# A change to a kernel

A Trainium2 kernel in raw Bass. Each change is traced through the code before it is run; then its result is given, and at the end why.

## The inputs

From the reference program:

~~~python
D_MODEL = 1024
BATCH = 1
SEQ = 256
DEPTH = 1
CHUNK = 64
Q_BLOCK = 128
MEM_LEN = 256
EPS = 1e-6
MLA_HEADS = 4
MLA_Q_RANK = 256
MLA_KV_RANK = 128
MLA_NOPE = 64
MLA_ROPE = 32
MLA_V = 128
ROPE_THETA = 10000.0
FOX_HEADS = 4
FOX_DIM = 64
CHK_HEADS = 4
CHK_DIM = 64
CHK_LEFT = 8
BAND = (CHK_LEFT + 1) * CHUNK
REL_MAX = 128
REL_SIZE = (CHUNK - 1) + REL_MAX + 1
A_WIDTH = MLA_HEADS * MLA_V
B_WIDTH = FOX_HEADS * FOX_DIM
C_WIDTH = CHK_HEADS * CHK_DIM
MIX_WIDTH = A_WIDTH + B_WIDTH + C_WIDTH
IN_SIZES = (MLA_Q_RANK, MLA_KV_RANK, MLA_ROPE,
            B_WIDTH, B_WIDTH, B_WIDTH, FOX_HEADS,
            C_WIDTH, C_WIDTH, C_WIDTH)
IN_WIDTH = sum(IN_SIZES)
IN_SPLIT_POINTS = tuple(int(v) for v in np.cumsum(IN_SIZES)[:-1])
CROSS_HEADS = 4
CROSS_DIM = 128
CROSS_WIDTH = CROSS_HEADS * CROSS_DIM
FFN_HIDDEN = ((-(-(8 * D_MODEL) // 3) + 255) // 256) * 256
DEPTH_2 = 2
N_EVEN = (DEPTH_2 + 1) // 2
N_ODD = DEPTH_2 // 2
GM_GROUPS = 4
GM_CH = D_MODEL // 8
def setup_inputs(seed=0):
    out = dict(first_inputs(seed))
    for name, value in second_inputs(seed + 1).items():
        if name != "x":
            out[name + "_2"] = value
    return out
def setup_inputs(seed=0):
    import zlib
    import numpy as np
    out = dict(_drawn_inputs(seed))
    spreads = {}
    factors = {'norm_cross': 8.0,
     'norm_mem': 6.01,
     'norm_mix_2': 5.898,
     'norm_ffn_2': 38.6,
     'ev_g_v_2': 41.723,
     'ev_b_s_2': 30.842,
     'ev_pool_scale_2': 22.169,
     'od_lam_q1_2': 64.0,
     'od_lam_k1_2': 64.0,
     'od_lam_q2_2': 131.375,
     'od_lam_k2_2': 7.397,
     'od_g_sub_2': 200.0,
     'final_norm_2': 22.5,
     'norm_ffn': 5.046}
    for name, (base, spread) in spreads.items():
        noise = np.random.default_rng([zlib.crc32(name.encode()), seed]).standard_normal(out[name].shape)
        drawn = base * np.exp(spread * noise) if base else spread * noise
        out[name] = jnp.asarray(drawn.astype(out[name].dtype))
    for name, factor in factors.items():
        out[name] = (out[name] * factor).astype(out[name].dtype)
    return out
~~~

## The kernel

This version passes the check below. Parts that the changes do not touch are left out, as marked.

~~~python
from contextlib import ExitStack
import numpy as np
import concourse.bass as bass
from concourse import mybir
P = 128
D = 1024
KT = D // P
T = 256
NB = T // P
EPS = 1e-6
NEG = -1e30
MLA_H, NOPE, ROPE, MLA_V = 4, 64, 32, 128
# ... lines 13 to 29 left out
AX = mybir.AxisListType.X
# ... lines 31 to 82 left out
def program(nc, d, out):
    ctx = ExitStack()
    with ctx:
# ... lines 86 to 88 left out
        def sem(name):
            if name not in sems:
                sems[name] = ctx.enter_context(nc.semaphore(name))
            return sems[name]
# ... lines 93 to 104 left out
        X = sb("X", NB * D)[:, :].rearrange("p (b n) -> p b n", b=NB)
        cols = sb("cols", NCOLS)
        ident = sb("ident", P)[:, :]
        iota = sb("iota", P)[:, :]
        MOD = sb("MOD", 96)
# ... lines 110 to 126 left out
        def bc(a, n):
            return a.unsqueeze(2).to_broadcast([a.shape[0], a.shape[1], n])
        def r3(a, n):
            return a.rearrange("p (a b) -> p a b", a=n)
# ... lines 131 to 133 left out
        one = Region()
# ... lines 135 to 138 left out
        relb = one.take(2 * 4 * T).rearrange("p (b h k) -> p b h k", b=2, h=4)
# ... lines 140 to 180 left out
        two = Region()
# ... lines 182 to 205 left out
        do = r3(three.take(2 * D), NB)
# ... lines 207 to 242 left out
        mx = r3(sb("mx", 16)[:, :], 4)
        sums = r3(sb("sums", 16)[:, :], 4)
# ... lines 245 to 251 left out
        def norm(src, dst, segs, junk=None):
            return dict(src=src, dst=dst, segs=segs, junk=junk or dst)
        whole = [(0, D)]
        NORMS = {
# ... lines 256 to 260 left out
            "cross": norm(lambda b: X[:, b, :], lambda b: HN[:, b, :], whole),
# ... lines 262 to 268 left out
            "end2": norm(lambda b: X[:, b, :], lambda b: HN[:, b, :], whole, lambda b: dqk[:, 0, b, :]),
        }
        at = 0
        for k, (name, n) in enumerate(NORMS.items()):
            n["no"], n["col"] = k, at
            at += 2 * len(n["segs"])
        assert at <= 76, at
        ss, rms, rstd = stat[:, 0:76], stat[:, 76:152], stat[:, 152:228]
        def widths(segs):
            groups = []
            for i, (lo, hi) in enumerate(segs):
                if groups and groups[-1][2] == hi - lo:
                    groups[-1][1] += 1
                else:
                    groups.append([i, i + 1, hi - lo])
            return groups
        PAIRED = (0, 2, 1, 3)
        def unit_of(kind, b, g=0):
            u = dict(kind=kind, b=b)
            if kind == "mla":
                u["qk"] = [[(mq_t[0:QK, h, b * P:(b + 1) * P], mk_t[0:QK, h, :])] for h in range(4)]
                u["v"] = lambda kb, h: mkv[:, kb, h * 192 + 64:(h + 1) * 192]
                u["scale"], u["dv"], u["mask"] = float(QK) ** -0.5, 128, chunked
                u["out"] = ymix[:, b, 0:512]
            elif kind == "fox":
                u["qk"] = []
# ... lines 295 to 301 stand in the diff
                u["v"] = lambda kb, m: pc[:, kb, PAIRED[m] * 64:(PAIRED[m] + 1) * 64]
                u["scale"], u["dv"], u["mask"] = 0.125, 64, causal
                u["out"] = ymix[:, b, 512:768]
            elif kind == "chk":
                u["qk"] = []
                for h in PAIRED:
                    q = slice(64 * (h % 2), 64 * (h % 2) + 64)
                    u["qk"].append([(cqk[q, h // 2, b * P:(b + 1) * P], cqk[q, 2 + h // 2, :])])
                u["v"] = lambda kb, m: pe_[:, kb, PAIRED[m] * 64:(PAIRED[m] + 1) * 64]
                u["scale"], u["dv"], u["mask"] = 0.125, 64, "rel"
                u["out"] = ymix[:, b, 768:1024]
            elif kind == "cross":
                u["qk"] = [[(cross_q[:, h, b * P:(b + 1) * P], cross_k[:, h, :])] for h in range(4)]
                u["v"] = lambda kb, h: cross_v[:, kb, h * P:(h + 1) * P]
                u["scale"], u["dv"], u["mask"] = float(P) ** -0.5, 128, None
                u["out"] = cross_o[:, b, :]
            else:
                u["qk"] = []
                for i in range(4):
                    h, q = 2 * g + i % 2, slice(64 * (i // 2), 64 * (i // 2) + 64)
                    u["qk"].append([(dq_t[q, h, b * P:(b + 1) * P], dk_t[q, h, :])])
                u["v"] = lambda kb, i: proj[:, kb, 2048 + (2 * g + i % 2) * P:2048 + (2 * g + i % 2 + 1) * P]
                u["scale"], u["dv"], u["mask"] = 0.125, 128, causal_3
                u["out"] = do[:, b, 2 * g * P:(2 * g + 2) * P]
            return u
        PAIRS = {"wo": ("y", 3648, 7744), "odo": ("sub", None, None)}
        PAIR_NO = {stage: i for i, stage in enumerate(PAIRS)}
        def pair_parts(stage, i):
            norm_, high_0, low_0 = PAIRS[stage]
            if i == 0 and high_0 is None:
                return None
            if i == 0:
                return r3(act_parts_r[:, high_0:high_0 + SLOT], KT), r3(act_parts_r[:, low_0:low_0 + SLOT], KT)
            return r3(parts_r[:, 0:SLOT], KT), r3(weights_low((stage, 1)), KT)
        ATT = {"self": [unit_of(k, b) for k in ("mla", "fox", "chk") for b in range(NB)],
               "cross": [unit_of("cross", b) for b in range(NB)],
               "diff": [unit_of("diff", b, g) for b in range(NB) for g in range(4)]}
        n = 0
# ... lines 340 to 345 stand in the diff
        tile_no = {}
        chunk_no = {name: i for i, name in enumerate(STREAM)}
        released = {}
        HT_PARTS = {"mix": 4, "mem": 8, "ffn": 12, "od": 16}
        def weights(name):
            s = chunk_no[name] % SLOTS
            return ring[:, s * SLOT:s * SLOT + SIZE.get(name, SLOT)]
        def weights_low(name):
            s = chunk_no[name] % SLOTS
            return ring_r[:, s * SLOT:s * SLOT + IN_PARTS_SIZE.get(name, SLOT)]
        def weights_high(name):
            buffers = start_high if name in START_PARTS else w_high
            return buffers[:, split_no[name] % 2, 0:IN_PARTS_SIZE[name]]
        def wait_weights(eng, name):
            i = chunk_no[name]
            eng.wait_ge(sem(f"arrived{i % SLOTS}"), 16 * (i // SLOTS + 1))
        def tile(name):
            return ps[:, tile_no[name] % 8, :]
        def wait_tile(eng, name):
            i = tile_no[name]
            eng.wait_ge(sem(f"filled{i % 8}"), i // 8 + 1)
            return tile(name)
        def drained(ins, name):
            ins.then_inc(sem(f"drained{tile_no[name] % 8}"), 1)
        def wait_drained(eng, name):
            i = tile_no[name]
# ... lines 372 to 397 left out
        def _(pe):
            def claim(name):
                i = len(tile_no)
                tile_no[name] = i
# ... lines 402 to 404 left out
            def publish(ins, name):
                ins.then_inc(sem(f"filled{tile_no[name] % 8}"), 1)
                return sem(f"filled{tile_no[name] % 8}"), tile_no[name] // 8 + 1
# ... lines 408 to 411 left out
            def parts(name, nk=KT):
                pe.wait_ge(sem("weights_low"), split_no[name] + 1)
                return r3(weights_high(name), nk), r3(weights_low(name), nk)
# ... lines 415 to 438 left out
            def rows(chunk, name, src, w, n, nk=KT, norm=None, ready=None):
                for b in range(NB):
                    t = claim((name, b))
                    for k in range(nk):
# ... lines 443 to 446 left out
                        mm = pe.matmul(t[:, 0:n], src[:, k, b * P:(b + 1) * P], w[:, k, :],
                                       start=(k == 0), stop=(k == nk - 1))
# ... lines 449 to 484 left out
            def fill(t, name):
                for _ in range(FILLERS.get(name, 0)):
                    pe.matmul(t[:, 0:P], ident, iota, start=True, stop=True)
            def turn(norm, nk=KT):
                for b in range(NB):
                    turn_block(norm, b, nk)
            def turn_block(norm, b, nk=KT):
                n = NORMS[norm]
                for i in range(0, nk, 4):
                    t = claim((norm, b, i))
                    if i == 0:
                        fill(t, (norm, b))
                        pe.wait_ge(sem("normed"), NB * n["no"] + b + 1)
                    for k in range(i, min(i + 4, nk)):
                        mm = pe.transpose(t[:, (k - i) * P:(k - i + 1) * P], n["dst"](b)[:, k * P:(k + 1) * P], ident)
                    publish(mm, (norm, b, i))
            def turned_block(tile_, chunk, name, w, b, js=range(2), norm=None):
                c = slice(b * P, (b + 1) * P)
                for j in js:
                    for k in range(KT):
                        if norm is not None and j == k % 4 == 0:
                            wait_drained(pe, (norm, b, k))
                        mm = pe.matmul(tile_[:, j * T + b * P:j * T + (b + 1) * P], w[:, k, j * P:(j + 1) * P], HT[:, k, c],
                                       start=(k == 0), stop=(k == KT - 1))
                if b == NB - 1 and 1 in js:
                    released[chunk] = publish(mm, name)
            def turned_by_block(norm, chunk, name):
                w = r3(weights(chunk), KT)
                parts_of = [w[:, :, i * 256:(i + 1) * 256] for i in range(2)]
                t = [claim((name, i)) for i in range(2)]
                turned_block(t[0], chunk, (name, 0), parts_of[0], 0, norm=norm)
                turned_block(t[1], chunk, (name, 1), parts_of[1], 0, [0])
                turn_block(norm, 1)
                turned_block(t[1], chunk, (name, 1), parts_of[1], 0, [1])
                turned_block(t[0], chunk, (name, 0), parts_of[0], 1, norm=norm)
                turned_block(t[1], chunk, (name, 1), parts_of[1], 1)
            def first_turn(norm):
                return lambda b, k: turn_block(norm, 0) if (b, k) == (1, 6) else None
            def turn_heads(name, src, width, heads):
                for b in range(NB):
                    for i in range(0, heads, 4):
                        t = claim((name, b, i))
                        for h in range(i, i + 4):
                            mm = pe.transpose(t[0:width, (h - i) * P:(h - i + 1) * P],
# ... lines 529 to 560 stand in the diff
                scores(units[1])
                for i, u in enumerate(units):
                    turn_probs(u)
                    if i + 2 < len(units):
                        scores(units[i + 2])
                    if i:
                        values(units[i - 1])
                values(units[-1])
            def spread(name, diag, n=8):
                pe.wait_ge(sem("diag"), SPREADS[name] + 1)
                for i in range(0, n, 4):
                    t = claim(("spread", name, i))
                    for k in range(i, i + 4):
                        mm = pe.matmul(t[:, (k - i) * P:(k - i + 1) * P], ones, diag[:, k * P:(k + 1) * P], start=True, stop=True)
                    publish(mm, ("spread", name, i))
            pe.wait_ge(sem("consts"), 48)
            pe.wait_ge(sem("made"), 3)
            turn("mix")
            for i in range(5):
                name = ("win", i)
                if i == 0:
                    wait_weights(pe, name)
                    rows(name, name, HT, r3(weights(name), KT), WIN[1], norm="mix")
                elif i in (1, 3):
                    turned_in_parts(name, 0 if i == 1 else None, start_ht)
                else:
# ... lines 587 to 611 left out
            rows_pair("wo", {(0, 0, 3): ("y", 1), (1, 1, 4): ("cross", 0)})
            wait_weights(pe, ("wcq",))
            turned_by_block("cross", ("wcq",), "wcq")
            pe.wait_ge(sem("stored"), STORED["wcq"])
            attention(ATT["cross"])
# ... lines 617 to 640 left out
            for c in range(6):
# ... lines 642 to 644 left out
                nk = 4 if c < 5 else 2
                w = parts(name, nk)
                pe.wait_ge(sem("act_ready"), (4 * c + nk) // 2)
                order = [(k, b) for k in range(nk) for b in range(NB)] if c < 5 else [(k, b) for b in range(NB) for k in range(nk)]
# ... lines 649 to 658 left out
            def experts(l):
# ... lines 660 to 698 left out
                for bank in range(8):
                    pe.wait_ge(sem(f"drained{bank}"), (len(tile_no) - 1 - bank) // 8 + 1)
# ... lines 701 to 714 left out
                for b in range(NB):
                    t = claim((f"slots_{l}", b))
                    for a in range(3):
                        mm = pe.transpose(t[:, a * P:(a + 1) * P], chosen[:, a, b, :], ident)
                    publish(mm, (f"slots_{l}", b))
                for bank in range(8):
                    pe.wait_ge(sem(f"drained{bank}"), (len(tile_no) - 1 - bank) // 8 + 1)
# ... lines 722 to 848 left out
        def _(act):
# ... lines 850 to 855 left out
            def root(name, x=None, arrived=None, between=lambda: None):
                n = NORMS[name]
                ns = len(n["segs"])
                for b in range(NB):
# ... lines 860 to 866 left out
                    for i, (lo, hi) in enumerate(n["segs"]):
                        step(act.activation(n["junk"](b)[:, lo:hi], n["src"](b)[:, lo:hi], ACT.Square, accum_out=ss[:, c + i:c + i + 1]))
                    settle()
                    for i, j, width in widths(n["segs"]):
                        ins = act.activation(rms[:, c + i:c + j], ss[:, c + i:c + j], ACT.Sqrt, bias=vec[:, 58:59] if name == "sub" else eps,
                                             scale=1.0 / width)
# ... lines 873 to 879 left out
            def gain_second(name, b, g, shift):
                t = wait_tile(act, (name, b, 4))
                for k in range(4, KT):
                    ins = act.activation(HT[:, k, b * P:(b + 1) * P], t[:, (k - 4) * P:(k - 3) * P], ACT.Identity,
                                         bias=shift[:, k:k + 1], scale=g[:, k:k + 1])
# ... lines 885 to 891 left out
            def stored(name):
                last = name_of_last[0]
                i = tile_no[last]
                act.wait_ge(sem(f"drained{i % 8}"), i // 8 + 1)
                act.sem_inc(sem("stored"), 1)
            name_of_last = [None]
            def put(dst, name, func=ACT.Copy, src=None):
                store(dst, name, func, src)
                name_of_last[0] = name
            def high_part(name):
                n = split_no[name]
                wait_weights(act, name)
                if n >= 2:
                    s, v = released[IN_PARTS[n - 2]]
                    act.wait_ge(s, v)
                dst, src = weights_high(name), weights(name)[:, 0:IN_PARTS_SIZE[name]]
                if name == ("gu", 0):
                    dst, src = r3(dst, KT)[:, :, 256:], r3(src, KT)[:, :, 256:]
                act.activation(dst, src, ACT.Copy).then_inc(sem("weights_high"), 1)
            def pair_high(stage, i, half):
                k = slice(4 * half, 4 * half + 4)
                wait_weights(act, (stage, i))
                act.activation(pair_parts(stage, i)[0][:, k], r3(weights((stage, i)), KT)[:, k], ACT.Copy).then_inc(sem(f"pair_high_{i}"), 1)
            def pair_tokens_high(stage, b):
                for i in (0, 4):
                    wait_drained(act, (PAIRS[stage][0], b, i))
                c = slice(b * P, (b + 1) * P)
                act.activation(ht_parts[0][:, :, c], HT[:, :, c], ACT.Copy).then_inc(sem("pair_ht_high"), 1)
# ... lines 920 to 932 stand in the diff
                soft(units[0])
                for i, u in enumerate(units):
                    if i + 1 < len(units):
                        soft(units[i + 1])
                    put_probs(u)
                    behind(i)
            act.wait_ge(sem("made"), 3)
            load_table(ACT.Sqrt)
            root("mix", arrived="x_loaded")
            act.wait_ge(sem("consts"), 48)
            high_part(("win", 1))
            act.wait_ge(sem("mem_loaded"), 16)
            root("mem")
            high_part(("win", 2))
            for b in range(NB):
                put(pa[:, b, :], (("win", 0), b), src=lambda t: t[:, 0:416])
            i = tile_no[(("win", 0), 1)]
            act.wait_ge(sem(f"drained{i % 8}"), i // 8 + 1)
            root("lat")
            for i in range(2):
                put(fqk[:, 2 * i:2 * i + 2].rearrange("p a t -> p (a t)"), (("win", 1), i))
            high_part(("win", 3))
            for b in range(NB):
                put(pc[:, b, :], (("win", 2), b), src=lambda t: t[:, 0:260])
            stored("pc")
            high_part(("win", 4))
            for i in range(2):
                put(cqk[:, 2 * i:2 * i + 2].rearrange("p a t -> p (a t)"), (("win", 3), i))
            high_part(("ck",))
            for b in range(NB):
                put(pe_[:, b, :], (("win", 4), b), src=lambda t: t[:, 0:256])
            stored("win")
            for b in range(NB):
                put(mq[:, b, :], ("mq", b), src=lambda t: t[:, 0:384])
            for half in range(2):
                for b in range(NB):
                    put(mkv[:, b, half * 384:(half + 1) * 384], ("mkv", half, b), src=lambda t: t[:, 0:384])
            stored("mla")
            high_part(("cv",))
            for i in range(2):
                put(cross_k[:, 2 * i:2 * i + 2].rearrange("p a t -> p (a t)"), ("ck", i))
            act.wait_ge(sem("forget_in"), 1)
            step(act.activation(fz[:, 2], fz[:, 1], ACT.Exp))
            settle()
            act.activation(fz[:, 3], fz[:, 2], ACT.Ln, bias=unit).then_inc(sem("forget_ln"), 1)
            load_table(ACT.Exp)
            for name, dst in (("mq_t", mq_t), ("mk_t", mk_t)):
                for b in range(NB):
                    put(dst[0:QK, :, b * P:(b + 1) * P], (name, b, 0), src=lambda t: r3(t[0:QK, :], 4))
                    i = tile_no[(name, b, 0)]
                    act.wait_ge(sem(f"drained{i % 8}"), i // 8 + 1)
                    act.sem_inc(sem("heads_turned"), 1)
            for b in range(NB):
                put(cross_v[:, b, :], ("cv", b))
            stored("cv")
            y = NORMS["y"]
            def y_square(u):
                i, b = u["no"] // NB, u["b"]
                lo, hi = y["segs"][i]
                wait_drained(act, ("o", u["no"]))
                c = y["col"] + 3 * b + i
                step(act.activation(HN[:, b, lo:hi], ymix[:, b, lo:hi], ACT.Square, accum_out=ss[:, c:c + 1]))
            attention(ATT["self"], lambda i: y_square(ATT["self"][i - 2]) if i >= 2 else None)
            load_table(ACT.Sqrt)
            for b in range(NB):
# ... lines 998 to 1000 left out
                step(act.activation(rms[:, c:c + 1], ss[:, c:c + 1], ACT.Sqrt, bias=eps, scale=1.0 / 512))
                act.activation(rms[:, c + 1:c + 3], ss[:, c + 1:c + 3], ACT.Sqrt, bias=eps, scale=1.0 / 256).then_inc(sem("rooted"), 1)
# ... lines 1003 to 1005 left out
            act.wait_ge(sem("normed"), NB * y["no"] + NB)
# ... lines 1007 to 1010 left out
            root("cross", "wo")
# ... lines 1012 to 1014 left out
            load_table(ACT.Exp)
            for i in range(2):
                put(cross_q[:, 2 * i:2 * i + 2].rearrange("p a t -> p (a t)"), ("wcq", i))
            stored("wcq")
            attention(ATT["cross"])
            load_table(ACT.Sqrt)
            for b in range(NB):
                put(cross_t[:, :, b * P:(b + 1) * P], ("cross_t", b, 0), src=lambda t: r3(t, 4))
                i = tile_no[("cross_t", b, 0)]
# ... lines 1024 to 1027 left out
            for i in range(FT // 2):
                if i >= 2:
                    act.wait_ge(sem("act_ready"), i - 1)
                put(silu_g[:, i % 2], (("gu", i), 0), ACT.Silu)
                t = tile_no[(("gu", i), 0)]
# ... lines 1033 to 1039 left out
            for b in range(NB):
# ... lines 1041 to 1044 left out
                step(act.activation(HN[:, b, :], X[:, b, :], ACT.Square, accum_out=ss[:, end + b:end + b + 1]))
# ... lines 1046 to 1049 left out
                act.activation(HN[:, b, :], x_rows[:, b, :], ACT.Square, accum_out=ss[:, mix + b:mix + b + 1]).then_inc(sem("end_squares"), 1)
# ... lines 1051 to 1054 left out
            def sub_squares(b):
                act.wait_ge(sem("y_ready"), 2 + b)
                for i, (lo, hi) in enumerate(sub["segs"]):
                    c = sub["col"] + 8 * b + i
                    step(act.activation(HN[:, b, lo:hi], do[:, b, lo:hi], ACT.Square, accum_out=ss[:, c:c + 1]))
            def sub_root(b):
                c = slice(sub["col"] + 8 * b, sub["col"] + 8 * b + 8)
                settle()
                act.activation(rms[:, c], ss[:, c], ACT.Sqrt, bias=vec[:, 58:59], scale=1.0 / P).then_inc(sem("rooted"), 1)
            def experts(l):
# ... lines 1065 to 1067 left out
                def put_queries(h):
                    put(pq_t[:, 2 * h:2 * h + 2].rearrange("p a t -> p (a t)"), ((("pq", l, h // 2), h % 2), 0))
                    stored(f"pq_{l}_{h}")
                def put_scores(h):
                    put(sc[:, 2 * h:2 * h + 2].rearrange("p s b n -> p (s b n)"), (f"sc_{l}", h))
# ... lines 1073 to 1102 left out
                act.activation(chosen_h[:, 2], fin_v.rearrange("p (h b) k -> p h b k", b=NB), ACT.Exp).then_inc(sem("gate_exp"), 1)
# ... lines 1104 to 1127 left out
                def expert(j, turn=None):
                    def at_(n, each=1):
                        return n if turn is None else turn * (STEP * each) + n
                    def arrived(kind, n):
                        count = 16 * (l * len(range(n % E_SLOTS, TILES, E_SLOTS)) + n // E_SLOTS + 1) if kind == "v" else \
                            16 * (l * LATE // E_SLOTS + (n - EARLY) // E_SLOTS + 1)
                        act.wait_ge(sem(f"expert_{kind}{n % E_SLOTS}_arrived"), count if turn is None else turn * (16 * STEP // E_SLOTS) + count)
# ... lines 1135 to 1153 left out
            for i in range(2):
                put(ug_t[:, 2 * i:2 * i + 2].rearrange("p a t -> p (a t)"), (("ev", 0), i), ACT.Gelu)
            for b in range(NB):
                put(vg[:, b, :], (("ev", 1), b), ACT.Gelu)
# ... lines 1158 to 1160 left out
            act.activation(bn.rearrange("p (b n) -> p b n", b=2)[:, :, 2:3], bn.rearrange("p (b n) -> p b n", b=2)[:, :, 1:2],
                           ACT.Sqrt, bias=eps).then_inc(sem("v_root"), 1)
            for b in range(NB):
                put(pl[:, b, :], (("ev", 2), b))
            put(bs_row.rearrange("p a b -> p (a b)"), ("spread", "b_s", 0))
            stored("ev")
            for i in range(0, 8, 4):
                put(diag_2[:, i * P:(i + 4) * P], ("spread", "g1_0", i))
            stored("g1_0")
            for g in range(0, 4, 2):
                put(pl_t[:, g:g + 2].rearrange("p a t -> p (a t)"), ("pool", g))
                i = tile_no[("pool", g)]
# ... lines 1173 to 1179 left out
            for i in range(6):
                for b in range(NB):
                    put(proj[:, b, i * 512:(i + 1) * 512], (("od", i), b))
# ... lines 1183 to 1186 left out
                if i == 0:
# ... lines 1188 to 1191 left out
                    act.activation(lam2, lam2, ACT.Exp).then_inc(sem("lam_exp"), 1)
            stored("od")
            for a, (name, dst) in enumerate((("dq_t", dq_t), ("dk_t", dk_t))):
                for b in range(NB):
                    for h in (0, 4):
                        put(dst[:, h:h + 4, b * P:(b + 1) * P], (name, b, h), src=lambda t: r3(t, 4))
                        i = tile_no[(name, b, h)]
                        act.wait_ge(sem(f"drained{i % 8}"), i // 8 + 1)
                        act.sem_inc(sem("heads_turned"), 1)
            for i in range(0, 8, 4):
                put(rt3.rearrange("p a n -> p (a n)")[:, i * P:(i + 4) * P], ("spread", "g1_1", i))
# ... lines 1203 to 1206 left out
            wait_tile(act, ("s", ATT["diff"][-1]["no"], 1))
# ... lines 1208 to 1216 left out
        def _(dve):
# ... lines 1218 to 1224 left out
            def minus_two_over_rms(name, b):
                n = NORMS[name]
                ns = len(n["segs"])
                dve.wait_ge(sem("rooted"), NB * n["no"] + b + 1)
# ... lines 1229 to 1232 left out
                for i, j, width in widths(n["segs"]):
                    step(dve.tensor_scalar(mean[:, i:j], ss[:, c][:, i:j], 1.0 / width, e, ALU.mult, ALU.add))
# ... lines 1235 to 1243 left out
                step(dve.scalar_tensor_tensor(out=r, in0=sq, scalar=-3.0, in1=r, op0=ALU.add, op1=ALU.mult))
# ... lines 1245 to 1252 left out
                    ins = dve.tensor_scalar(n["dst"](b)[:, lo:hi], n["src"](b)[:, lo:hi], r[:, i:i + 1], -0.5, ALU.mult, ALU.mult)
# ... lines 1254 to 1257 left out
            def scale(name, blocks=range(NB)):
                for b in blocks:
                    scale_block(name, b)
            def gain(name, dst, g, shift=None, nk=KT):
                for b in range(NB):
                    gain_block(name, b, dst, g, shift, nk)
                gained(name, shift, nk)
            def gain_block(name, b, dst, g, shift=None, nk=KT):
                for i in range(0, nk if shift is None else 4, 4):
                    j = min(i + 4, nk)
# ... lines 1268 to 1271 left out
                    else:
                        for k in range(i, j):
                            ins = dve.tensor_scalar(dst[:, k, b * P:(b + 1) * P], t[:, (k - i) * P:(k - i + 1) * P], g[:, k:k + 1],
                                                    shift[:, k:k + 1], ALU.mult, ALU.add)
# ... lines 1276 to 1278 left out
            def gained(name, shift=None, nk=KT):
                last = 4 * ((nk - 1) // 4) if shift is None else 0
# ... lines 1281 to 1302 left out
            def wait_own_tile(name):
                i = tile_no[name]
                dve.wait_ge(sem(f"drained{i % 8}"), i // 8 + 1)
# ... lines 1306 to 1308 left out
                dve.wait_ge(sem(f"pair_high_{i}"), 2 * PAIR_NO[stage] + half + 1)
                dve.tensor_tensor(low_[:, k], r3(weights((stage, i)), KT)[:, k], high[:, k].bitcast(F32), ALU.subtract).then_inc(sem(f"pair_low_{i}"), 1)
            def pair_tokens_low(stage, b):
                c = slice(b * P, (b + 1) * P)
                dve.wait_ge(sem("pair_ht_high"), NB * PAIR_NO[stage] + b + 1)
                dve.tensor_tensor(ht_parts[1][:, :, c], HT[:, :, c], ht_parts[0][:, :, c].bitcast(F32), ALU.subtract).then_inc(sem("pair_ht"), 1)
            def add_to_x(tiles, row=None, norm=None, first=lambda: None, before_last=lambda: None):
                for n, ((b, half), name) in enumerate(tiles):
                    if n == len(tiles) - 1:
                        before_last()
                    t = wait_tile(dve, name)
                    part = X[:, b, half * 512:(half + 1) * 512]
                    if row is None:
                        drained(dve.tensor_tensor(part, part, t, ALU.add), name)
                    else:
                        tmp = hn_flat[:, (2 * b + half) * 512:(2 * b + half + 1) * 512]
                        drained(dve.tensor_tensor(tmp, t, row[:, half * 512:(half + 1) * 512], ALU.mult), name)
                        wait_own_tile(name)
                        step(dve.tensor_tensor(part, part, tmp, ALU.add))
                    if half == 1:
                        for tile_ in range(n + 1):
                            wait_own_tile(tiles[tile_][1])
                        settle()
                        dve.sem_inc(sem("x_ready"), 1)
                        if b == 0 and norm is not None:
                            scale_block(norm, 0)
# ... lines 1335 to 1354 stand in the diff
                step(dve.reciprocal(rinv[:, k, :], sums[:, u["no"] % 4, :]))
                settle()
                w = rinv[:, k, :]
                if u["kind"] == "diff":
                    step(dve.tensor_tensor(wcoef[:, k, :], w, coef, ALU.mult))
                    settle()
                    w = wcoef[:, k, :]
                t = wait_tile(dve, ("o", u["no"]))
                n = 4 * u["dv"]
                if u["kind"] in ("fox", "chk"):
                    dst = u["out"].rearrange("p (a b n) -> p b a n", a=2, b=2)
                    src = t[:, 0:n].rearrange("p (b a n) -> p b a n", a=2, b=2)
                    w = w.rearrange("p (b a) -> p b a", b=2).unsqueeze(3).to_broadcast([P, 2, 2, u["dv"]])
                else:
                    dst = r3(u["out"] if u["kind"] != "diff" else dtmp[:, k, :], 4)
                    src, w = r3(t[:, 0:n], 4), bc(w, u["dv"])
                drained(dve.tensor_tensor(dst, src, w, ALU.mult), ("o", u["no"]))
                if u["kind"] == "diff":
                    wait_own_tile(("o", u["no"]))
                    pair = dtmp[:, k, :].rearrange("p (m h n) -> p h m n", h=2, m=2)
                    step(dve.tensor_tensor(r3(u["out"], 2), pair[:, :, 0, :], pair[:, :, 1, :], ALU.add))
            def attention(units, behind=lambda i: None):
                soft(units[0])
                soft(units[1])
                for i, u in enumerate(units):
                    if i + 2 < len(units):
                        dve.wait_ge(sem("probs"), u["no"] + 1)
# ... lines 1382 to 1387 left out
                wait_own_tile(("o", units[-1]["no"]))
                settle()
            ada_done = [0]
            def modulation(n):
                for b in range(ada_done[0], ada_done[0] + n):
# ... lines 1393 to 1396 left out
                    dve.tensor_tensor_reduce(out=x, in0=x, in1=c_row, scale=1.0, scalar=0.0, op0=ALU.mult, op1=ALU.add,
                                             accum_out=MOD[:, b:b + 1]).then_inc(sem("ada_block_read"), 1)
                ada_done[0] += n
            def add_ada_bias(l):
                dve.wait_ge(sem("ada_block_read"), (48, ADA_BLOCKS)[l])
                part = MOD[:, 48 * l:48 * l + 48]
                step(dve.tensor_tensor(part, part, col("ada_b", 48 * l, 48), ALU.add))
                settle()
            def mod_gain(g, l, i):
                step(dve.scalar_tensor_tensor(out=gain_of(l, i), in0=mod(l, i), scalar=1.0, in1=g, op0=ALU.add, op1=ALU.mult))
                settle()
                return gain_of(l, i)
            def diagonal(name, dst, v, n=8, factor=1.0):
                settle()
                dve.scalar_tensor_tensor(out=r3(dst[:, 0:n * P], n), in0=ident.unsqueeze(1).to_broadcast([P, n, P]), scalar=factor,
                                         in1=bc(v, P), op0=ALU.mult, op1=ALU.mult).then_inc(sem("diag"), 1)
            def rotate(dst1, dst2, x1, x2, c, s, tmp):
# ... lines 1414 to 1418 left out
                step(dve.tensor_tensor(dst2, tmp[2], tmp[3], ALU.add))
# ... lines 1420 to 1423 left out
            scale("mix")
# ... lines 1425 to 1427 left out
            scale("mem")
            low_part(("win", 2))
            scale("lat")
            lat_g = cols[:, COLS["q_norm"][0]:COLS["q_norm"][0] + 3]
            gain("lat", lat_t, lat_g, nk=3)
# ... lines 1433 to 1438 left out
            for h in range(4):
                step(dve.tensor_tensor(relb[:, :, h, :], relb[:, :, h, :], chunked, ALU.add))
            dve.wait_ge(sem("stored"), STORED["pc"])
            step(dve.tensor_tensor(fz[:, 0], pc[:, :, 256:260], col("f_bias").unsqueeze(1).to_broadcast([P, NB, 4]), ALU.add))
# ... lines 1443 to 1448 left out
            dve.wait_ge(sem("stored"), STORED["mla"])
            for b in range(NB):
                q = mq[:, b, :].rearrange("p (h n) -> p h n", h=4)
                c = rot[:, b, 0:16].unsqueeze(1).to_broadcast([P, 4, 16])
                s = rot[:, b, 16:32].unsqueeze(1).to_broadcast([P, 4, 16])
# ... lines 1454 to 1487 left out
            add_to_x([((b, i), (("wo", i), b)) for b in range(NB) for i in range(2)], norm="cross",
                     first=lambda: gain_block("cross", 0, HT, col("norm_cross")))
            scale("cross", [1])
            gain_block("cross", 1, HT, col("norm_cross"))
            gained("cross")
# ... lines 1493 to 1495 left out
            attention(ATT["cross"])
# ... lines 1497 to 1500 left out
            scale("ffn", [1])
# ... lines 1502 to 1525 left out
            def end_add(b):
                for half in range(2):
                    t = wait_tile(dve, ("down", b, half))
                    part = X[:, b, half * 512:(half + 1) * 512]
                    drained(dve.tensor_tensor(part, part, t, ALU.add), ("down", b, half))
# ... lines 1531 to 1545 left out
            def end_means(b):
                m = newton[:, 16 * b:16 * b + 8]
                dve.wait_ge(sem("end_squares"), b + 1)
                step(dve.tensor_scalar(m[:, 0:1], ss[:, end + b:end + b + 1], 1.0 / D, EPS, ALU.mult, ALU.add))
# ... lines 1550 to 1552 left out
                step(dve.scalar_tensor_tensor(out=m[:, 1:2], in0=ss[:, mix + b:mix + b + 1], scalar=1.0 / D, in1=m[:, 2:3], op0=ALU.mult, op1=ALU.add))
                settle()
                dve.sem_inc(sem("end_means"), 1)
            def end_scale(b):
# ... lines 1557 to 1564 left out
                step(dve.scalar_tensor_tensor(out=r, in0=sq, scalar=-3.0, in1=r, op0=ALU.add, op1=ALU.mult))
# ... lines 1566 to 1586 left out
            def experts(l):
                scale(f"peer_{l}", [1])
# ... lines 1589 to 1595 left out
                def best_16(chains):
                    others = len(chains) - 1
                    for op in range(5):
                        for src, rest, v, at_ in chains:
# ... lines 1600 to 1602 left out
                            elif op == 1:
                                ins = dve.max_index(at_[:, lo], v[:, lo], src)
                            elif op == 2:
                                ins = dve.match_replace(rest, v[:, lo], src, 4 * NEG)
                            elif op == 3:
# ... lines 1608 to 1612 left out
                for i in range(4):
# ... lines 1614 to 1619 left out
                    step(dve.tensor_tensor(cand[:, m, 0:16], v0[:, :, 0:1].to_broadcast([P, 4, TOPK]), v1, ALU.add))
                    step(dve.tensor_tensor(cand[:, m, 16:72].rearrange("p m (i j) -> p m i j", j=8),
                                           v0[:, :, 1:8].unsqueeze(3).to_broadcast([P, 4, 7, 8]),
                                           v1[:, :, 0:8].unsqueeze(2).to_broadcast([P, 4, 7, 8]), ALU.add))
                    step(dve.tensor_tensor(cand[:, m, 72:80], v0[:, :, 8:16], v1[:, :, 0:1].to_broadcast([P, 4, 8]), ALU.add))
# ... lines 1625 to 1641 left out
                    step(dve.tensor_scalar(row, row, -1.0, 0.0, ALU.add, ALU.max))
                    step(dve.scalar_tensor_tensor(out=column, in0=whole_p, scalar=72.0, in1=column, op0=ALU.is_lt, op1=ALU.mult))
                    settle(1)
                    step(dve.scalar_tensor_tensor(out=row, in0=whole_p, scalar=-64.0, in1=row, op0=ALU.add, op1=ALU.max))
# ... lines 1646 to 1652 left out
                    for a in range(2):
                        step(dve.tensor_tensor(r3(eq[:, i % 2, a], 64), iota[:, 0:TOPK].unsqueeze(1).to_broadcast([P, 64, TOPK]),
# ... lines 1655 to 1659 left out
                    for a in range(2):
                        e = eq[:, i % 2, a].rearrange("p (m k n) -> p m k n", m=4, k=TOPK)
                        settle(1)
                        step(dve.tensor_tensor(e, e, top_f[:, a, m].unsqueeze(2).to_broadcast([P, 4, TOPK, TOPK]), ALU.mult))
                    for a in range(2):
                        settle(1 + a)
                        picked = eq[:, i % 2, a].rearrange("p (h b k n) -> p h b k n", h=2, b=NB, n=TOPK)
                        for b in range(NB):
                            step(dve.tensor_reduce(chosen_h[:, a, 2 * i:2 * i + 2, b], picked[:, :, b], AX, ALU.add))
                dve.wait_ge(sem("gate_exp"), l + 1)
                gate = chosen_h[:, 2]
                step(dve.tensor_reduce(gsum[:, 1].rearrange("p (h b) -> p h b", b=NB), gate, AX, ALU.add))
# ... lines 1672 to 1674 left out
                step(dve.tensor_tensor(gate, gate, gsum[:, 0].rearrange("p (h b) -> p h b", b=NB).unsqueeze(3).to_broadcast([P, 8, NB, TOPK]), ALU.mult))
# ... lines 1676 to 1683 left out
                def one_hots(g):
# ... lines 1685 to 1687 left out
                    rows_of = slots_t[:, 0, at_:at_ + GROUP].unsqueeze(2).to_broadcast([P, GROUP, P])
                    dve.tensor_tensor(hot[:, u, 0], iota.unsqueeze(1).to_broadcast([P, GROUP, P]), rows_of, ALU.is_equal)
# ... lines 1690 to 1767 left out
                def expert(j, turn=None):
# ... lines 1769 to 1777 left out
                    dve.tensor_tensor(e, ps[:, 4 + j % 2, 0:T], half_s[:, j % 2], ALU.add).then_inc(sem("expert_summed"), 1)
# ... lines 1779 to 1796 left out
                for b in range(NB):
                    for half in range(2):
# ... lines 1799 to 1804 left out
                        step(dve.tensor_tensor(part, part, tmp, ALU.add))
# ... lines 1806 to 1819 left out
            step(dve.tensor_tensor(ws_m, r3(w[:, 0:512], 4), tri_2.unsqueeze(1).to_broadcast([P, 4, P]), ALU.mult))
# ... lines 1821 to 1844 left out
            for b in range(NB):
# ... lines 1846 to 1851 left out
                dve.tensor_tensor(part, part, ug_t[:, :, c], ALU.add).then_inc(sem("even_spatial"), 1)
# ... lines 1853 to 1864 left out
            scale("mix_1")
# ... lines 1866 to 1879 left out
            step(dve.tensor_scalar(ang[:, 1], ang[:, 0], float(1 / two_pi), magic, ALU.mult, ALU.add))
# ... lines 1881 to 1883 left out
            for p in (p1, p2, p3):
                step(dve.scalar_tensor_tensor(out=ang[:, 0], in0=ang[:, 1], scalar=-float(p), in1=ang[:, 0], op0=ALU.mult, op1=ALU.add))
# ... lines 1886 to 1888 left out
            step(dve.tensor_scalar(ang[:, 3], ang[:, 0], float(np.pi / 2), None, ALU.add))
# ... lines 1890 to 1892 left out
            step(dve.tensor_tensor(ang[:, 3], ang[:, 3], ang[:, 1], ALU.add))
# ... lines 1894 to 1900 left out
            step(dve.tensor_reduce(lam2, lam_p, AX, ALU.add))
# ... lines 1902 to 1915 left out
            for a in range(2):
                dve.wait_ge(sem("stored"), STORED[f"od{2 * a + 1}"])
                for b in range(NB):
                    x = proj[:, b, a * D:(a + 1) * D].rearrange("p (m n) -> p m n", m=16)
                    y = dqk[:, a, b, :].rearrange("p (m n) -> p m n", m=16)
                    c = ang[:, 5, b, :].unsqueeze(1).to_broadcast([P, 16, 32])
                    s = ang[:, 4, b, :].unsqueeze(1).to_broadcast([P, 16, 32])
# ... lines 1923 to 1937 left out
            g_sub = vec[:, 56:57].to_broadcast([P, 8])
# ... lines 1939 to 1961 left out
        def _(pool):
# ... lines 1963 to 1968 left out
            def pick(l, i):
                m, q = slice(4 * i, 4 * i + 4), slice(64 * i, 64 * i + 64)
                pool.wait_ge(sem("picks"), POOL_GROUPS * l + i + 1)
                for a in range(2):
                    e = eq[:, i % 2, a].rearrange("p (m k n) -> p m k n", m=4, k=TOPK)
                    step(pool.tensor_tensor(e, e, top_f[:, a, m].unsqueeze(2).to_broadcast([P, 4, TOPK, TOPK]), ALU.mult))
                for n in (8, 4, 2):
                    for a in range(2):
                        e = r3(eq[:, i % 2, a], 64)
                        settle(1)
                        step(pool.tensor_tensor(e[:, :, 0:n], e[:, :, 0:n], e[:, :, n:2 * n], ALU.add))
                for a in range(2):
                    e = eq[:, i % 2, a].rearrange("p (h b k n) -> p h b k n", h=2, b=NB, n=TOPK)
                    settle(1 + a)
                    for b in range(NB):
                        step(pool.tensor_tensor(chosen_h[:, a, 2 * i:2 * i + 2, b], e[:, :, b, :, 0], e[:, :, b, :, 1], ALU.add))
# ... lines 1985 to 2007 left out
        def _(sp):
# ... lines 2009 to 2011 left out
            sp.dma_start(ident, d["perm"][:, 0:P]).then_inc(sem("consts"), 16)
# ... lines 2013 to 2023 left out
            def load_experts(l):
# ... lines 2025 to 2066 left out
                for n in range(EARLY, EARLY + STEP):
# ... lines 2068 to 2072 left out
                    elif m > EARLY:
# ... lines 2074 to 2088 left out
            sp.dma_start(relb.rearrange("p b h k -> p (b h k)"), d["rel"]).then_inc(sem("masks"), 16)
# ... lines 2090 to 2128 left out
H_READY = {n: i + 1 for i, n in enumerate(("mix", "lat", "mem", "y", "cross", "ffn", "mix_0", "even_y", "peer_0", "mix_1", "sub", "peer_1"))}
# ... lines 2130 to 2132 left out
STORED = {n: i + 1 for i, n in enumerate(("pc", "win", "mla", "cv", "wcq", "vg", "ev", "g1_0", *head_stores(0),
# ... lines 2134 to 2138 left out
def _layout(a):
# ... lines 2140 to 2144 left out
    for i, name in enumerate(STREAM):
        kind, j = name[0], name[1] if len(name) > 1 else 0
        c = slice(512 * j, 512 * j + 512)
        if kind == "win":
# ... lines 2149 to 2151 left out
        elif kind == "empty":
            continue
        elif kind == "ck":
            t = _tiles(ckv[:, 0:512])
        elif kind == "cv":
            t = _tiles(ckv[:, 512:])
        elif kind == "wo":
            t = _tiles(m["w_o"][0][:, c])
        elif kind == "wcq":
            t = _tiles(m["w_cq"][0])
        elif kind == "wco":
            t = _tiles(m["w_co"][0])
        elif kind == "gu":
            t = _tiles(np.concatenate([gu[:, 256 * j:256 * j + 256], gu[:, FFN + 256 * j:FFN + 256 * j + 256]], 1))
        elif kind == "down":
            t = _tiles(down[512 * j:min(512 * j + 512, FFN)])
        elif kind == "ev":
            t = _tiles(ev[:, c])
        elif kind == "evs":
            t = np.concatenate([m["ev_w_s_2"][0].transpose(2, 0, 1).reshape(P, -1), m["ev_w_pool_2"][0].transpose(1, 0, 2).reshape(P, -1)], 1)
        elif kind == "evo":
            t = _tiles(m["ev_w_out_2"][0][:, c])
        elif kind == "pq":
            t = _tiles(m["peer_w_q_2"][name[1]].reshape(D, -1)[:, 512 * name[2]:512 * name[2] + 512])
        elif kind == "od":
# ... lines 2177 to 2222 left out
def kernel(**inputs):
# ... lines 2224 to 2227 left out
    d = {k: nc.dram_tensor(f"in_{k}", v.shape, mybir.dt.from_np(v.dtype), kind="ExternalInput").ap() for k, v in arrays.items()}
    out = nc.dram_tensor("out_0", (1, T, D), F32, kind="ExternalOutput").ap()
# ... lines 2230 to 2232 left out
~~~

## The check

Each version is built for the chip and then run in the instruction-level simulator with its race detector on. The run must end, and the outputs must be finite and agree with the reference within bounds. A version can fail by a data race, a semaphore race, a deadlock, NaN or inf, wrong values, a read of memory that it has not written, or a refusal by the build. The simulator fills memory that was never written with NaN and refuses most reads of bytes that still belong to an earlier tile. The race detector takes semaphore waits and drains, with what follows from them, as order. Queue order serves between TensorE's matmuls and transposes, except in the row-tile case below; on another engine it does not order a compute instruction's write after an earlier compute instruction's read, whatever the distance. It also counts as data races, when nothing orders them, two engines on one PSUM bank and 32-partition quadrant, reads included; two matmuls from different row tiles of one tiling mode into one bank and quadrant; and two Pool instructions in which different Q7 cores both read or both write the same 16 partitions, the cores being counted from each operand's start partition. A wait on an engine's compute instruction covers its earlier compute instructions. Most reads of SBUF or PSUM bytes last written under another tensor's name are refused, padding included.

## Change 1, to the kernel above

~~~diff
--- before.py
+++ after.py
@@ -295,7 +295,7 @@
                 for h in PAIRED:
                     q = slice(64 * (h % 2), 64 * (h % 2) + 64)
                     pairs = [(fqk[q, h // 2, b * P:(b + 1) * P], fqk[q, 2 + h // 2, :])]
-                    for s in range(NB):
+                    for s in range(b + 1):
                         pairs.append((tri[:, s, b * P:(b + 1) * P], flb[:, s, h, :]))
                         pairs.append((nfl[:, s, h, :], tri[:, s, :]))
                     u["qk"].append(pairs)
@@ -340,6 +340,8 @@
         for units in ATT.values():
             for u in units:
                 u["no"] = n
+                u["kb"] = NB if u["kind"] == "cross" else u["b"] + 1
+                u["hp"] = 4 // u["kb"]
                 sbuf, pbuf, ptbuf = (s_buf3, p_buf3, pt_buf3) if u["kind"] == "diff" else (s_buf, p_buf, pt_buf)
                 u["s"], u["p"], u["pt"] = sbuf[:, n % 2], pbuf[:, n % 2], ptbuf[:, n % 2]
                 n += 1
@@ -529,32 +531,34 @@
                                               src[:, b, h * width:(h + 1) * width], ident)
                         publish(mm, (name, b, i))
             def scores(u):
-                for half in range(2):
+                n, hp = u["kb"] * P, u["hp"]
+                for half in range(u["kb"]):
                     t = claim(("s", u["no"], half))
-                    for m in range(2):
-                        pairs = u["qk"][2 * half + m]
+                    for m in range(hp):
+                        pairs = u["qk"][hp * half + m]
                         for i, (q, k) in enumerate(pairs):
-                            mm = pe.matmul(t[:, m * T:(m + 1) * T], q, k, start=(i == 0), stop=(i == len(pairs) - 1))
+                            mm = pe.matmul(t[:, m * n:(m + 1) * n], q, k[:, 0:n], start=(i == 0), stop=(i == len(pairs) - 1))
                     publish(mm, ("s", u["no"], half))
             def turn_probs(u):
-                for half in range(2):
+                nk, hp = u["kb"], u["hp"]
+                for half in range(nk):
                     t = claim(("pt", u["no"], half))
                     if half == 0:
                         fill(t, ("probs", u["no"]))
                         pe.wait_ge(sem("probs"), u["no"] + 1)
-                    for m in range(2):
-                        for kb in range(NB):
-                            mm = pe.transpose(t[:, (2 * m + kb) * P:(2 * m + kb + 1) * P],
-                                              u["p"][:, 2 * half + m, kb * P:(kb + 1) * P], ident)
+                    for m in range(hp):
+                        for kb in range(nk):
+                            mm = pe.transpose(t[:, (nk * m + kb) * P:(nk * m + kb + 1) * P],
+                                              u["p"][:, hp * half + m, kb * P:(kb + 1) * P], ident)
                     publish(mm, ("pt", u["no"], half))
             def values(u):
                 t = claim(("o", u["no"]))
                 fill(t, ("values", u["no"]))
                 pe.wait_ge(sem("probs_turned"), u["no"] + 1)
                 for m in range(4):
-                    for kb in range(NB):
+                    for kb in range(u["kb"]):
                         mm = pe.matmul(t[:, m * u["dv"]:(m + 1) * u["dv"]], u["pt"][:, m, kb, :], u["v"](kb, m),
-                                       start=(kb == 0), stop=(kb == NB - 1))
+                                       start=(kb == 0), stop=(kb == u["kb"] - 1))
                 publish(mm, ("o", u["no"]))
             def attention(units):
                 scores(units[0])
@@ -920,13 +924,17 @@
             def soft(u):
                 k = u["no"] % 4
                 act.wait_ge(sem("maxima"), u["no"] + 1)
+                n = u["kb"] * P
                 for m in range(4):
-                    ins = act.activation(u["p"][:, m, :], u["s"][:, m, :], ACT.Exp, bias=mx[:, k, m:m + 1], accum_out=sums[:, k, m:m + 1])
+                    ins = act.activation(u["p"][:, m, 0:n], u["s"][:, m, 0:n], ACT.Exp, bias=mx[:, k, m:m + 1], accum_out=sums[:, k, m:m + 1])
                 ins.then_inc(sem("probs"), 1)
             def put_probs(u):
-                for half in range(2):
-                    put(u["pt"][:, 2 * half:2 * half + 2].rearrange("p m a q -> p (m a q)"), ("pt", u["no"], half))
-                i = tile_no[("pt", u["no"], 1)]
+                if u["kb"] == 1:
+                    put(u["pt"][:, :, 0, :], ("pt", u["no"], 0), src=lambda t: r3(t, 4))
+                else:
+                    for half in range(2):
+                        put(u["pt"][:, 2 * half:2 * half + 2].rearrange("p m a q -> p (m a q)"), ("pt", u["no"], half))
+                i = tile_no[("pt", u["no"], u["kb"] - 1)]
                 act.wait_ge(sem(f"drained{i % 8}"), i // 8 + 1)
                 act.sem_inc(sem("probs_turned"), 1)
             def attention(units, behind=lambda i: None):
@@ -1335,20 +1343,24 @@
                             first()
             def soft(u):
                 k = u["no"] % 4
-                for half in range(2):
+                n, hp = u["kb"] * P, u["hp"]
+                for half in range(u["kb"]):
                     t = wait_tile(dve, ("s", u["no"], half))
-                    dst = u["s"][:, 2 * half:2 * half + 2, :]
+                    dst, src = u["s"][:, hp * half:hp * (half + 1), 0:n], r3(t, hp)
                     if u["mask"] is None:
-                        ins = dve.tensor_scalar(dst, r3(t, 2), u["scale"], None, ALU.mult)
+                        ins = dve.tensor_scalar(dst, src, u["scale"], None, ALU.mult)
                     else:
-                        if isinstance(u["mask"], str):
+                        if not isinstance(u["mask"], str):
+                            mask = u["mask"][:, u["b"], 0:n].unsqueeze(1).to_broadcast([P, hp, n])
+                        elif hp == 2:
                             mask = relb[:, u["b"], half::2, :]
                         else:
-                            mask = u["mask"][:, u["b"], :].unsqueeze(1).to_broadcast([P, 2, T])
-                        ins = dve.scalar_tensor_tensor(out=dst, in0=r3(t, 2), scalar=u["scale"], in1=mask, op0=ALU.mult, op1=ALU.add)
+                            mask = relb[:, u["b"]].rearrange("p (a b) k -> p b a k", b=2)[:, :, :, 0:n]
+                            dst, src = [x.rearrange("p (b a) k -> p b a k", b=2) for x in (dst, src)]
+                        ins = dve.scalar_tensor_tensor(out=dst, in0=src, scalar=u["scale"], in1=mask, op0=ALU.mult, op1=ALU.add)
                     drained(ins, ("s", u["no"], half))
-                wait_own_tile(("s", u["no"], 1))
-                dve.tensor_reduce(mx[:, k, :], u["s"], AX, ALU.max, negate=True).then_inc(sem("maxima"), 1)
+                wait_own_tile(("s", u["no"], u["kb"] - 1))
+                dve.tensor_reduce(mx[:, k, :], u["s"][:, :, 0:n], AX, ALU.max, negate=True).then_inc(sem("maxima"), 1)
             def weigh(u):
                 k = u["no"] % 2
                 dve.wait_ge(sem("probs"), u["no"] + 1)
~~~

### Trace

1. The diff, hunk by hunk.
 - `unit_of`, fox: the forget-gate pairs run over `range(b + 1)`, touching `tri`, `flb`, `nfl`.
 - `ATT` loop: new fields `u["kb"]` (key blocks, 1 or 2) and `u["hp"]` (heads per score tile, 4 or 2).
 - PE `scores`, `turn_probs`, `values`: tile counts, PSUM columns and key range follow `kb` and `hp`; semaphores `filled*`, `probs`, `probs_turned`.
 - ACT `soft`, `put_probs`: widths of `p` and `s`, one or two evacuations into `pt`, name of the last tile.
 - DVE `soft`: widths of `s`, mask views of `relb` and of the causal masks, last-tile name, reduce width.

2. The numbers. For b=0 in mla, fox, chk and diff, kb=1, hp=4, n=128. For b=1, kb=2, hp=2, n=256, which gives the old shapes. For cross, kb=NB=2 and hp=2. A score tile is 4*128 = 512 or 2*256 = 512 fp32 columns, one 2 KiB bank either way. `r3(t, hp)` gives [128,4,128] or [128,2,256].

3. Does fox lose a term at b=0? The dropped pairs are `tri[:, 1, 0:128]` against `flb[:, 1, h, :]`, and `nfl[:, 1, h, :]` against `tri[:, 1, :]`, now limited to keys 0..127. With `tri` the cumulative-sum triangle, source positions 128..255 contribute nothing to positions 0..127, so both were zero there. At b=1 the range is still 2. The construction of `tri` is left out; nothing printed contradicts this reading.

4. Are keys 128..255 really masked for queries 0..127? Fox and diff use causal masks. Mla uses `chunked`; chk has `relb + chunked`. Chunks are 64 wide, so queries 0..127 lie in chunks 0 and 1 and keys from 128 in chunk 2 or later, while `CHK_LEFT` looks only left. The dropped probabilities were exp of about -1e30, zero. Values hold.

5. Tile bookkeeping. For kb=1 the tiles claimed are ("s",no,0), ("pt",no,0) and ("o",no). DVE `soft` drains s once, `put_probs` drains pt once, and DVE drains o. Waits on the last tile use `u["kb"] - 1`, so index 0 for kb=1 and 1 for kb=2, both claimed. The printed outside use, `wait_tile(act, ("s", ATT["diff"][-1]["no"], 1))`, names the last diff unit with b=1, kb=2, so it exists. The bank waits in `experts` are computed from `len(tile_no)`, so the shifted rotation follows. No missing increment, no deadlock here.

6. `turn_probs` and `put_probs` at kb=1: head m goes to columns m*128..m*128+127, from `u["p"][:, m, 0:128]`, which ACT `soft` wrote over `0:n`. ACT copies `r3(t, 4)` [128,4,128] to `pt[:, :, 0, :]`. `values` reads only `pt[:, m, 0, :]` with start and stop both true. No unwritten half is read. Max reduction reads `s[:, :, 0:128]`, just written. That suspicion closes.

7. Mask order for chk at hp=4. `relb[:, 0]` viewed `p (a b) k -> p b a k` gives positions (b,a) = (0,0),(0,1),(1,0),(1,1), heads 0,2,1,3, equal to `PAIRED`. The dst and src views `(b a)` hold positions 0..3 in that order. Shapes are [128,2,2,128] on all three operands. Such four-dimensional views already go through DVE in `weigh`. One PSUM input only. Legal and aligned.

8. Accumulation in the bank: each head's group closes before the next opens, and the next head's `start` clears has-written bits, not data. Four groups in sequence in one bank keep their sums.

9. Which array rows do the score matmuls use? For chk, `q = slice(64 * (h % 2), 64 * (h % 2) + 64)` with h from (0,2,1,3): m=0,1 use partitions 0..63, m=2,3 use partitions 64..127. Contraction is 64, so these are row tiles 0 and 64 of one tiling mode. Before the change, half 0 took m=0,1 and half 1 took m=2,3, hence each bank received one row tile only.

10. Now for chk b=0: `hp=4`, one `claim(("s", no, 0))`, and the inner loop issues
 - m=0: rows 0..63 to columns 0..127,
 - m=1: rows 0..63 to columns 128..255,
 - m=2: rows 64..127 to columns 256..383,
 - m=3: rows 64..127 to columns 384..511,
 all on output partitions 0..127 of one bank. Does anything stand between m=1 and m=2? Only the loop; `publish` comes after m=3, and there is no wait. The Trainium skill, on PSUM, states that two TensorE writes from different row tiles of one tiling mode into one bank and quadrant raise the collision error or give silently wrong sums. The check's queue-order allowance excludes precisely this pair. The columns being disjoint does not help, since the rule is by bank and quadrant.

11. The other kinds. Mla has QK = 96 rows from partition 0 for every head, so one position. Fox b=0 also mixes rows 0..63 and 64..127 in one bank, though full-row `tri` matmuls sit between them, so it is less clear-cut. Diff b=0 uses `64 * (i // 2)`: i=0,1 low rows, i=2,3 high rows, again back to back in one bank, for all four groups. At b=1 halves separate the row tiles as before.

12. Weighing. Masks, shapes, semaphores and tile names hold by the printed lines. The merge of four heads into one score bank puts row tile 0 and row tile 64 into the same bank and quadrants with no ordering, certain for chk b=0 and diff b=0 on every schedule. Chk comes earlier, in the self attention. The numerical result may well look right in simulation, yet the detector is expected to report the pair as a PSUM data race first.

Verdict before the run: it fails with a data race (chance of passing: 4 in 100).

### Result

The version was refused by the build.

~~~text
AssertionError: scalar_tensor_tensor: in1 lowers to [[32768, 128], [256, 2], [512, 2], [1, 128]], which has 3 free dimensions of more than one element; the compiler back end takes at most two besides the partition dimension (contiguous dimensions merge: slice or rearrange the operand so that they do, or issue one scalar_tensor_tensor per outer index) (the compiler back end: "ScalarTensorTensor instruction requires 2D or 3D inputs")
  line 1224, in program: @block.vector
  line 1487, in _: attention(ATT["self"])
  line 1394, in attention: soft(units[i + 2])
  line 1360, in soft: ins = dve.scalar_tensor_tensor(out=dst, in0=src, scalar=u["scale"], in1=mask, op0=ALU.mult, op1=ALU.add)
~~~

## Trying a fix

The message names `in1`, the mask of `chk` at b=0 with `hp == 4`. The new `relb` view orders heads 0, 2, 1, 3: steps [256, 2] and [512, 2], then 128 keys [1, 128]. 512 times 2 is not 256, so nothing merges and three free dimensions remain; [32768, 128] is the partition dimension. Step 7 called this view legal. One instruction per pair, `half::2`, leaves two. Splitting only the mask would keep the fault of steps 9 to 11: `scores` puts row tiles 0 and 64 into one bank for `chk` and `diff`, likely `fox` too. A repair needs a separate count of heads per score tile: four for `mla` at b=0, two elsewhere, with a matching PSUM slice and last-tile name. Probability tiles may keep `hp`, since their transposes use all 128 rows.

~~~diff
--- before.py
+++ after.py
@@ -343,4 +343,5 @@
                 u["kb"] = NB if u["kind"] == "cross" else u["b"] + 1
                 u["hp"] = 4 // u["kb"]
+                u["hs"] = u["hp"] if u["kind"] == "mla" else 2
                 sbuf, pbuf, ptbuf = (s_buf3, p_buf3, pt_buf3) if u["kind"] == "diff" else (s_buf, p_buf, pt_buf)
                 u["s"], u["p"], u["pt"] = sbuf[:, n % 2], pbuf[:, n % 2], ptbuf[:, n % 2]
@@ -532,6 +533,6 @@
                         publish(mm, (name, b, i))
             def scores(u):
-                n, hp = u["kb"] * P, u["hp"]
-                for half in range(u["kb"]):
+                n, hp = u["kb"] * P, u["hs"]
+                for half in range(4 // hp):
                     t = claim(("s", u["no"], half))
                     for m in range(hp):
@@ -1344,8 +1345,8 @@
             def soft(u):
                 k = u["no"] % 4
-                n, hp = u["kb"] * P, u["hp"]
-                for half in range(u["kb"]):
+                n, hp = u["kb"] * P, u["hs"]
+                for half in range(4 // hp):
                     t = wait_tile(dve, ("s", u["no"], half))
-                    dst, src = u["s"][:, hp * half:hp * (half + 1), 0:n], r3(t, hp)
+                    dst, src = u["s"][:, hp * half:hp * (half + 1), 0:n], r3(t[:, 0:hp * n], hp)
                     if u["mask"] is None:
                         ins = dve.tensor_scalar(dst, src, u["scale"], None, ALU.mult)
@@ -1353,12 +1354,9 @@
                         if not isinstance(u["mask"], str):
                             mask = u["mask"][:, u["b"], 0:n].unsqueeze(1).to_broadcast([P, hp, n])
-                        elif hp == 2:
-                            mask = relb[:, u["b"], half::2, :]
                         else:
-                            mask = relb[:, u["b"]].rearrange("p (a b) k -> p b a k", b=2)[:, :, :, 0:n]
-                            dst, src = [x.rearrange("p (b a) k -> p b a k", b=2) for x in (dst, src)]
+                            mask = relb[:, u["b"], half::2, 0:n]
                         ins = dve.scalar_tensor_tensor(out=dst, in0=src, scalar=u["scale"], in1=mask, op0=ALU.mult, op1=ALU.add)
                     drained(ins, ("s", u["no"], half))
-                wait_own_tile(("s", u["no"], u["kb"] - 1))
+                wait_own_tile(("s", u["no"], 4 // hp - 1))
                 dve.tensor_reduce(mx[:, k, :], u["s"][:, :, 0:n], AX, ALU.max, negate=True).then_inc(sem("maxima"), 1)
             def weigh(u):
~~~

Every mask operand now has at most two free dimensions, and each score bank receives one 64-row tile, as before the change. For `chk`, `fox` and `diff` at b=0 two score tiles are claimed, published and drained, each read over its 256 written columns. Single-block keys and the four-head probability tile remain. The tile numbers still shift, which left-out bank uses might dislike, and the left-out construction of `tri` matters; the printed counts follow `len(tile_no)`, so passing is likely. Chance of passing: 85 in 100.

The patched version passed the check.

The run confirms that the patched version builds and passes the check; it was not run on a chip. The patch cures the refusal. It gives up four-head score tiles for `chk`, `fox` and `diff` at b=0, and no run tested the `fox` and `diff` part alone. The forecast's "each score bank receives one 64-row tile" is false for `mla` (96 rows), `cross` (128) and `fox`, whose score banks also take the full-row `tri` and `nfl` matmuls, as before the change. The forecast's doubts about bank uses and `tri` concerned left-out lines.

## Why change 1 failed

The rule comes from the build's message: each input of `scalar_tensor_tensor` may keep at most two free dimensions of more than one element after contiguous ones merge. Before the change, `relb[:, u["b"], half::2, :]` took one evenly spaced pair of heads per instruction, so the mask had only a head dimension and a key dimension. The broadcast masks of the other kinds have two as well.

On a chip. The build refuses this version, so no program exists and nothing reaches a chip.

The trace in hindsight. Step 7 went wrong. It checked the head order and then stated "Such four-dimensional views already go through DVE in `weigh`. ... Legal and aligned." The instruction in `weigh` is `dve.tensor_tensor(dst, src, w, ALU.mult)`, not `scalar_tensor_tensor`, and the limit was assumed to be shared. Lowering each operand to steps and counts would have shown the difference: `in0` is contiguous and merges, and `out` likely merges to four heads by 128 (the shape of `s_buf` is not printed), while `in1` does not.

Steps 9 to 11 describe a second fault that no run showed, since the build stopped first. The printed row slices and the check's rule on row tiles bear it out for `chk` and `diff` at b=0. The patched version does not have it: `hs` is 2 there and `range(4 // hp)` gives each half its own tile. Step 12 ranked this race first, although a build refusal precedes any run, and its statement that shapes hold repeats the error of step 7.

To carry over. When a change gives an input of `scalar_tensor_tensor` a new view, write its lowered steps and counts and count the free dimensions left after merging; a view accepted by `tensor_tensor` does not show that it is legal here.
